# A change to a kernel

A Trainium2 kernel in Tile. Each change is traced through the code before it is run; then its result is given, and at the end why.

## The inputs

From the reference program:

~~~python
D_MODEL = 1024
BATCH = 1
SEQ = 512
DEPTH = 1
ML_HEADS = 4
ML_HEAD_DIM = 128
ML_WIDTH = ML_HEADS * ML_HEAD_DIM
ML_CHUNK = 128
CONV_WIDTH = 4
ATT_Q_HEADS = 8
ATT_KV_HEADS = 2
ATT_HEAD_DIM = 64
ATT_WIDTH = ATT_Q_HEADS * ATT_HEAD_DIM
ATT_KV_WIDTH = ATT_KV_HEADS * ATT_HEAD_DIM
WINDOW = 128
ROPE_THETA = 10000.0
D_MIX = ML_WIDTH + ATT_WIDTH
COL_SIZES = (2 * ML_WIDTH, ML_WIDTH, ML_WIDTH, ML_HEADS, ML_HEADS, ATT_WIDTH, ATT_KV_WIDTH, ATT_KV_WIDTH)
SPLIT_POINTS = tuple(sum(COL_SIZES[:i + 1]) for i in range(len(COL_SIZES) - 1))
D_IN_PROJ = sum(COL_SIZES)
N_GROUPS = 4
EXPERTS_PER_GROUP = 8
N_EXPERTS = N_GROUPS * EXPERTS_PER_GROUP
TOP_K_INNER = 2
D_EXPERT = 256
LN_EPS = 1e-5
ALPHA = (2.0 * DEPTH) ** 0.25
BETA = (8.0 * DEPTH) ** -0.25
kernel_name = "hymba_mlstm_swa_hiermoe_deepnorm"
~~~

The reference program's inputs, by name, type and shape:

~~~text
x: float32 [1, 512, 1024]
w_in: float32 [1, 1024, 2824]
conv_w: float32 [1, 4, 1024]
conv_b: float32 [1, 1024]
mlstm_gate_bias: float32 [1, 2, 4]
mlstm_norm_w: float32 [1, 512]
attn_sinks: float32 [1, 8]
w_out: float32 [1, 1024, 1024]
ln1_w: float32 [1, 1024]
ln1_b: float32 [1, 1024]
w_group_router: float32 [1, 1024, 4]
b_group_router: float32 [1, 4]
w_expert_router: float32 [1, 1024, 32]
b_expert_router: float32 [1, 32]
w_exp_gate: float32 [1, 32, 1024, 256]
w_exp_up: float32 [1, 32, 1024, 256]
w_exp_down: float32 [1, 32, 256, 1024]
ln2_w: float32 [1, 1024]
ln2_b: float32 [1, 1024]
~~~

## The kernel

This version passes the check below. Parts that the changes do not touch are left out, as marked.

~~~python
from itertools import chain
import numpy as np
import concourse.bass as bass
import concourse.tile as tile
from concourse import mybir
from concourse._compat import with_exitstack
from concourse.masks import make_identity
F32 = mybir.dt.float32
F32R = mybir.dt.float32r
BF16 = mybir.dt.bfloat16
F16 = mybir.dt.float16
I32 = mybir.dt.int32
U32 = mybir.dt.uint32
AF = mybir.ActivationFunctionType
OP = mybir.AluOpType
AX = mybir.AxisListType
ENG = mybir.EngineType
T = 512
DM = 1024
NCH = 4
P = 128
DIN = 2824
NE = 32
DE = 256
CAP = 64
NBLK = 48
ALPHA = 2.0 ** 0.25
EPS = 1e-5
BIG = 200000.0
SLOT = 1056
N0, NM, NF, NR = 10, 15, 4, 10
FRONT = {"xc", "rows", "kT", "zt", "conv", "og", "st", "x1"}
XPAIRS = 1
NV = 2
def ap_of(src, offset, dims):
    return bass.AP(tensor=src.tensor, offset=src.offset + offset, ap=dims)
@with_exitstack
def layer_kernel(ctx, tc, x, w_in, conv_w, conv_b, gate_bias, norm_w, sinks, w_out, ln1_w, ln1_b,
# ... lines 39 to 41 left out
    V, A, G, TE, SP = nc.vector, nc.scalar, nc.gpsimd, nc.tensor, nc.sync
    C = ctx.enter_context(tc.tile_pool(name="consts", bufs=1))
    W = ctx.enter_context(tc.tile_pool(name="small", bufs=2))
    PS = ctx.enter_context(tc.tile_pool(name="psum", bufs=1, space=bass.MemoryType.PSUM))
    DR = ctx.enter_context(tc.tile_pool(name="dram", bufs=1, space=bass.MemoryType.DRAM))
    ctx.enter_context(tc.manual_schedule(engines={ENG.SP}))
    pools = {}
    def open_pool(key, n, size, side):
        cm = tc.tile_pool(name=key, bufs=n, side=side, reuse_waits="tile")
        pools[key] = (cm, cm.__enter__(), size)
    def close_pool(key):
        pools.pop(key)[0].__exit__(None, None, None)
    def slot(name, dt=F32, pool=None):
        _, p_, n = pools[pool or ("front" if name in FRONT else "mix")]
        return p_.tile([P, n], dt, tag="s", name=name)
    free = []
    def open_ring(key, n, side):
        open_pool(key, n, DM, side)
        free.extend([key] * n)
    def rslot(name, dt=F32):
        key = free.pop(0)
        return slot(name, dt, key)[:, :DM], key
# ... lines 64 to 68 left out
    def bank(name, n=512, tag="m"):
        return PS.tile([P, n], F32, tag=tag, name=name, bufs={"m": 4, "t": 2, "pj": 2}[tag])
    def show(name, ap):
        if dbg is not None and name in dbg:
            SP.dma_start(dbg[name], ap)
# ... lines 74 to 76 left out
    yd = DR.tile([2 * T, DM], F32, name="yd")
    COLS = [(2048, 264), (2312, 256), (2568, 256)] + [(256 * i, 256) for i in range(8)]
    raws = {}
    def load_w(i):
        c0, n = COLS[i]
        r = []
        for h in range(2):
            t = slot("wraw", pool="wr")[:, :4 * n].rearrange("p (j n) -> p j n", j=4)
            SP.dma_start(t, ap_of(win, h * 512 * DIN + c0, [[DIN, P], [P * DIN, 4], [1, n]]))
            r.append(t)
        raws[i] = r
# ... lines 88 to 94 left out
    ident = C.tile([P, P], F32, name="ident")
    make_identity(nc, ident)
    def bload(t, src, n):
        G.dma_start(t, ap_of(src, 0, [[0, P], [1, n]]))
        return t
    gbias = bload(C.tile([P, 8], F32, name="gbias"), gate_bias, 8)
    def par(*steps):
        steps = list(steps)
        while steps:
            for g in list(steps):
                if next(g, True):
                    steps.remove(g)
    def split(hi, lo, src, eng=V):
        A.activation(hi, src, AF.Copy)
        eng.tensor_tensor(lo, src, hi, op=OP.subtract)
    def mm3(o, lh, ll, rh, rl, start, stop):
        TE.matmul(o, lh, rh, start=start, stop=False)
        TE.matmul(o, ll, rh, start=False, stop=False)
        TE.matmul(o, lh, rl, start=False, stop=stop)
    def rsqrt(o, v, n):
        G.tensor_scalar(o, v, EPS, None, op0=OP.add)
        G.tensor_tensor(o, o, mhalf[:, 0:n], op=OP.pow)
    def ln_apply(xin, st, w, b, xo):
        mv = W.tile([P, 2], F32, name="lnmv")
        V.bn_aggr(mv, st)
        rs = W.tile([P, 1], F32, name="lnrs")
        rsqrt(rs, mv[:, 1:2], 1)
        for h in range(2):
            hs = slice(h * 512, (h + 1) * 512)
            V.scalar_tensor_tensor(xin[:, hs], xin[:, hs], mv[:, 0:1], w[:, hs], op0=OP.subtract,
                                   op1=OP.mult)
            V.scalar_tensor_tensor(xo[:, hs], xin[:, hs], rs, b[:, hs], op0=OP.mult, op1=OP.add)
    xh = [slot("xh", F32R, "xt").rearrange("p (j n) -> p j n", j=2) for _ in range(4)]
    xl = [slot("xl", F32R, "xt").rearrange("p (j n) -> p j n", j=2) for _ in range(4)]
    def x_t(c):
        for g in range(2):
            p_ = bank("xt", tag="t").rearrange("p (j n) -> p j n", j=4)
            for j in range(4):
                k = g * 4 + j
                TE.transpose(p_[:, j], xc[c][:, k * P:(k + 1) * P], ident)
            for h in range(2):
                q = g * 2 + h
                split(xh[q][:, :, c * P:(c + 1) * P], xl[q][:, :, c * P:(c + 1) * P],
                      p_[:, 2 * h:2 * h + 2])
    ws = {}
    def split_w(i):
        raw = raws.pop(i)
        n = COLS[i][1]
        r = []
        for h in range(2):
            hi = slot("wh", F32R, "wr")[:, :4 * n].rearrange("p (j n) -> p j n", j=4)
            lo = slot("wl", F32R, "wr")[:, :4 * n].rearrange("p (j n) -> p j n", j=4)
            split(hi, lo, raw[h])
            r.append((hi, lo))
        ws[i] = r
    def xs_mm(o, i, c):
        for j in range(8):
            hi, lo = ws[i][j // 4]
            cs = slice(c * P, (c + 1) * P)
            mm3(o, xh[j // 2][:, j % 2, cs], xl[j // 2][:, j % 2, cs], hi[:, j % 4], lo[:, j % 4],
                j == 0, j == 7)
# ... lines 156 to 159 left out
    gates = C.tile([P, NCH, 8], F32, name="gates")
    def unit_att(i, c):
        n = COLS[i][1]
        off = [0, 264, 520][i]
        p_ = bank("pj", tag="pj")
        xs_mm(p_[:, :n], i, c)
        if i == 0:
# ... lines 167 to 169 left out
        elif i == 1:
            A.copy(tq[c][:, off:off + n], p_[:, :n])
        else:
            A.copy(tq[c][:, off:648], p_[:, :648 - off])
            A.copy(av[:, c], p_[:, 648 - off:n])
    qk = []
    def qk_of(m):
        return qk[m // 2][:, m % 2]
    def unit_qk(m):
        i, half = 3 + m // 2, m % 2
        if not half:
            qk.append(slot("qk")[:, :DM].rearrange("p (j n) -> p j n", j=2))
        p_ = bank("pj", tag="pj")
        for j in range(8):
            hi, lo = ws[i][j // 4]
# ... lines 185 to 188 left out
        acc, th = cv[:, 0:T], cv[:, T:2 * T]
        A.activation(acc, p_, AF.Identity, bias=cb[:, m:m + 1], scale=cw[:, 3, m:m + 1])
        for j in range(3):
            s = 3 - j
            V.scalar_tensor_tensor(acc[:, s:], p_[:, :T - s], cw[:, j, m:m + 1], acc[:, s:],
                                   op0=OP.mult, op1=OP.add)
        A.activation(th, acc, AF.Tanh, scale=0.5)
        V.scalar_tensor_tensor(qk_of(m), th, 1.0, acc, op0=OP.add, op1=OP.mult)
    va, og = [], []
    def unit_v(i, h):
        hf = i - 7
        if not hf:
            va.append(slot("va")[:, :2 * 516].rearrange("p (c h d) -> p c h d", c=2, h=4))
            V.memset(va[h][:, :, :, 128:129], 1.0)
        p_ = bank("pj", tag="pj").rearrange("p (c n) -> p c n", c=2)
        for a in range(2):
            xs_mm(p_[:, a], i, 2 * h + a)
        A.copy(va[h][:, :, 2 * hf:2 * hf + 2, 0:128], p_.rearrange("p c (h d) -> p c h d", h=2))
    def unit_o(i, h):
        hf = i - 9
        if not hf:
            og.append(slot("og")[:, :DM].rearrange("p (c n) -> p c n", c=2))
        hs = slice(hf * 256, (hf + 1) * 256)
        p_ = bank("pj", tag="pj").rearrange("p (c n) -> p c n", c=2)
        for a in range(2):
            xs_mm(p_[:, a], i, 2 * h + a)
        A.activation(og[h][:, :, hs], p_, AF.Tanh, scale=0.5)
        V.scalar_tensor_tensor(og[h][:, :, hs], og[h][:, :, hs], 1.0,
                               nw[:, None, hs].to_broadcast([P, 2, 256]), op0=OP.add, op1=OP.mult)
    kT = slot("kT")[:, :DM].rearrange("p (v n) -> p v n", v=2)
    attT = []
# ... lines 220 to 242 left out
    def att_t(c):
        s = rq[c]
        if c % 2 == 0:
            attT.append(slot("attT")[:, :DM].rearrange("p (c g n) -> p c g n", c=2, g=4))
        p_ = bank("qt", tag="t").rearrange("p (j n) -> p j n", j=4)
        for j in range(4):
            TE.transpose(p_[:, j], s[:, j * P:(j + 1) * P], ident)
        A.copy(attT[c // 2][:, c % 2], p_)
        p2 = bank("kt", tag="t").rearrange("p (j n) -> p j n", j=4)
        for v in range(2):
            TE.transpose(p2[:, v], s[:, 512 + v * P:512 + (v + 1) * P], ident)
        A.copy(kT[:, :, c * P:(c + 1) * P], p2[:, 0:2])
    def att_s(c, v):
        if v == 0:
            pr[c] = slot("pr")[:, :DM].rearrange("p (h n) -> p h n", h=8)
            den[c] = W.tile([P, 5, 8], F32, name="den")
# ... lines 259 to 261 left out
        for a in range(2):
            for b in range(2):
                h = 4 * v + 2 * a + b
                rows = slice(64 * b, 64 * b + 64)
                o = pe[b][:, a] if c else pe[b][:, a, 1]
                TE.matmul(o, attT[c // 2][rows, c % 2, h // 2], kT[rows, v, k0:(c + 1) * P], start=True, stop=True)
        smv = sm.rearrange("p (a b) n -> p b a n", b=2)
        for b in range(2):
            if c:
                A.copy(smv[:, b], pe[b][:, :, 0])
            else:
                G.memset(smv[:, b], -1e30)
        for b in range(2):
            V.copy_predicated(smv[:, b], ktri[:, None].to_broadcast([P, 2, P]), pe[b][:, :, 1])
        d = den[c]
        hs = slice(4 * v, 4 * v + 4)
# ... lines 278 to 281 left out
        for h in range(4 * v, 4 * v + 4):
            A.activation(pr[c][:, h], pr[c][:, h], AF.Exp, bias=d[:, 2, h:h + 1], scale=0.125,
                         accum_out=d[:, 4, h:h + 1])
        A.activation(d[:, 3, hs], d[:, 3, hs], AF.Exp)
        V.tensor_add(d[:, 4, hs], d[:, 4, hs], d[:, 3, hs])
        V.reciprocal(d[:, 4, hs], d[:, 4, hs])
        for h in range(4 * v, 4 * v + 4):
            A.activation(pr[c][:, h], pr[c][:, h], AF.Copy, scale=d[:, 4, h:h + 1])
    pT = {}
    def att_p(c, v):
        p_ = bank("pt", tag="t").rearrange("p (h n) -> p h n", h=4)
        for h in range(4):
            TE.transpose(p_[:, h], pr[c][:, 4 * v + h], ident)
        t = slot("pT")[:, :DM].rearrange("p (t h n) -> p t h n", t=2, h=4)
        pT[c, v] = t
        V.tensor_mul(t[:, 1], p_, triu[:, None].to_broadcast([P, 4, P]))
        if c:
            V.tensor_mul(t[:, 0], p_, kprev[:, None].to_broadcast([P, 4, P]))
    def att_o(c):
        p_ = bank("av")
        for t in ((0, 1) if c else (1,)):
            for v in range(2):
                TE.matmul(p_[64 * v:64 * v + 64], av[:, c - 1 + t, 64 * v:64 * v + 64],
                          pT[c, v][:, t].rearrange("p h n -> p (h n)"),
                          start=(t == 0 or c == 0), stop=(t == 1))
        A.copy(attT[c // 2][:, c % 2], p_.rearrange("p (g n) -> p g n", g=4))
# ... lines 308 to 313 left out
    mcol = C.tile([P, 4], F32, name="mcol")
    tok = C.tile([P, 4, NCH, 4], F32, name="tok")
    dec = C.tile([P, NCH, 4], F32, name="dec")
    V.memset(mcol, 0.0)
    def gates_lf():
        f = gates[:, :, 4:8]
        u = W.tile([P, NCH, 4], F32, name="glf")
        V.scalar_tensor_tensor(u, f, -1.0, f, op0=OP.mult, op1=OP.min)
        A.activation(u, u, AF.Exp)
        A.activation(u, u, AF.Ln, bias=1.0)
        V.scalar_tensor_tensor(lfp[:, :, 0:4], f, 0.0, u, op0=OP.min, op1=OP.subtract)
        V.tensor_copy(ip[:, :, 0:4], gates[:, :, 0:4])
    def gates_rows():
        l2 = lfp.rearrange("p c h -> p (c h)")
        p_ = bank("gr", tag="t")
        TE.matmul(p_[:, 0:P], l2, triu, start=True, stop=True)
        TE.matmul(p_[:, P:2 * P], ip.rearrange("p c h -> p (c h)"), ident, start=True, stop=False)
        TE.matmul(p_[:, P:2 * P], l2, ntriu, start=False, stop=True)
        ab, ta = row[0], row[1]
        V.tensor_copy(ab, p_[:, 0:P])
# ... lines 334 to 336 left out
        for c in range(NCH - 1):
            r = slice(32 * c, 32 * c + 4)
            V.scalar_tensor_tensor(mcol[32 * c + 32:32 * c + 36, 0:1], cm[r, P - 1:P], mcol[r, 0:1],
                                   ab[r, P - 1:P], op0=OP.max, op1=OP.add)
        V.tensor_scalar(cm, cm, mcol[:, 0:1], None, op0=OP.max)
        V.tensor_scalar(mcol[:, 1:2], cm[:, P - 1:P], -1.0, None, op0=OP.mult)
        V.tensor_tensor(ab, ab, cm, op=OP.add)
        A.activation(row[3], cm, AF.Exp, bias=mcol[:, 0:1], scale=-1.0)
        A.activation(row[4], ab, AF.Exp, scale=-1.0)
        A.activation(row[5], ta, AF.Exp, bias=mcol[:, 1:2])
        A.activation(mcol[:, 2:3], mcol[:, 0:1], AF.Exp, bias=mcol[:, 1:2])
        V.tensor_scalar(cm, cm, -1.0, None, op0=OP.mult)
    def gates_tok():
        p_ = bank("gt", tag="t").rearrange("p (q n) -> p q n", q=4)
        for q, r in enumerate((1, 3, 4, 5)):
            TE.transpose(p_[:, q], row[r], ident)
        V.tensor_copy(tok, p_.rearrange("p q (c h) -> p q c h", c=NCH)[:, :, :, 0:4])
        V.tensor_scalar(tok[:, 3], tok[:, 3], 0.25 * 128.0 ** -0.5, None, op0=OP.mult)
        p2 = bank("gd", tag="t")
        TE.matmul(p2[:, 0:P], mcol[:, 2:3].to_broadcast([P, P]), ident, start=True, stop=True)
        V.tensor_copy(dec, p2[:, 0:P].rearrange("p (c h) -> p c h", c=NCH)[:, :, 0:4])
    st = {}
    hml = {}
    def ml_w(c):
        p_ = bank("mw").rearrange("p (h n) -> p h n", h=4)
        TE.matmul(p_, identb, negm[:, None].to_broadcast([P, 4, P]), start=True, stop=False)
        for h in range(4):
            r = 32 * c + h
            TE.matmul(p_[:, h], ident[:, r:r + 1].to_broadcast([P, P]), row[2], start=False, stop=h == 3)
        st[c] = slot("st")[:, :DM].rearrange("p (t h n) -> p t h n", t=2, h=4)
        for h in range(4):
            A.activation(st[c][:, 0, h], p_[:, h], AF.Exp, bias=tok[:, 0, c, h:h + 1])
    def ml_s(c):
        p_ = bank("ms").rearrange("p (h n) -> p h n", h=4)
        cs = slice(c * P, (c + 1) * P)
        for h in range(4):
            TE.matmul(p_[:, h], qk_of(4 + h)[:, cs], qk_of(h)[:, cs], start=True, stop=True)
        V.scalar_tensor_tensor(st[c][:, 0], p_, 0.25 * 128.0 ** -0.5, st[c][:, 0], op0=OP.mult,
                               op1=OP.mult)
        if c < NCH - 1:
            p2 = bank("mk", tag="t").rearrange("p (h n) -> p h n", h=4)
            for h in range(4):
                TE.transpose(p2[:, h], qk_of(4 + h)[:, cs], ident)
            for h in range(4):
                A.activation(st[c][:, 1, h], p2[:, h], AF.Copy, scale=tok[:, 3, c, h:h + 1])
    def ml_n(c):
        cs = slice(c * P, (c + 1) * P)
# ... lines 384 to 388 left out
        sm = W.tile([P, 4, 4], F32, name="mls")
        for g in range(2):
            pi = bank("ni")[:, 0:258].rearrange("p (h d) -> p h d", h=2)
            for a in range(2):
                h = 2 * g + a
                TE.matmul(pi[:, a], st[c][:, 0, h], vc[:, h], start=True, stop=True)
            if c:
                pc = bank("nc")[:, 0:258].rearrange("p (h d) -> p h d", h=2)
                for a in range(2):
                    h = 2 * g + a
                    TE.matmul(pc[:, a], qk_of(h)[:, cs], cst[:, h], start=True, stop=True)
                for a in range(2):
                    h = 2 * g + a
                    A.activation(num[:, h], pc[:, a], AF.Copy, scale=tok[:, 1, c, h:h + 1])
                V.tensor_add(num[:, 2 * g:2 * g + 2], num[:, 2 * g:2 * g + 2], pi)
            else:
                A.copy(num[:, 2 * g:2 * g + 2], pi)
        V.scalar_tensor_tensor(sm[:, 0], num[:, :, 128], -1.0, num[:, :, 128], op0=OP.mult, op1=OP.max)
# ... lines 407 to 409 left out
        bs = W.tile([P, 4, 6], F32, name="mlb")
        mv = W.tile([P, 4, 2], F32, name="mlmv")
# ... lines 412 to 418 left out
    def ml_g(c):
        hc = hml[c // 2][:, c % 2].rearrange("p h d -> p (h d)")
        V.tensor_mul(hc, hc, og[c // 2][:, c % 2])
    def ml_c(c):
        vc = va[c // 2][:, c % 2]
        for g in range(2):
            pu = bank("nu")[:, 0:258].rearrange("p (h d) -> p h d", h=2)
            for a in range(2):
                h = 2 * g + a
                TE.matmul(pu[:, a], st[c][:, 1, h], vc[:, h], start=True, stop=True)
            for a in range(2):
                h = 2 * g + a
                if c:
                    V.scalar_tensor_tensor(cst[:, h], cst[:, h], dec[:, c, h:h + 1], pu[:, a],
                                           op0=OP.mult, op1=OP.add)
                else:
                    V.tensor_copy(cst[:, h], pu[:, a])
    def part(e, i):
        src = (w_gate, w_up, w_down)[i // 2][0]
        a = src[e] if isinstance(e, int) else src[bass.ds(e, 1)].rearrange("o k n -> (o k) n")
        a = a.rearrange("(p j) n -> p j n", p=P)
        return a[:, i - 4] if i >= 4 else a[:, 4 * (i % 2):4 * (i % 2) + 4]
    def load_part(e, i):
        t, key = rslot("we")
        keys.append(key)
        if i < 4:
            t = t.rearrange("p (j n) -> p j n", j=4)
        SP.dma_start(t, part(e, i))
        return t
    keys = []
    def release(p, down):
        free.extend(keys[12 * p + 8:12 * p + 12] if down else keys[12 * p:12 * p + 8])
    loads = [(p, i, b) for p in range(16) for i in range(6) for b in range(2)]
    pairs = {p: ([], []) for p in range(16)}
    def prefetch(n):
        while loads and n > 0:
            p, i, b = loads.pop(0)
            pairs[p][b].append(load_part(2 * p + b, i))
            n -= 1
    def load_pair(es):
        r = ([], [])
        for i in range(6):
            for b in range(2):
                r[b].append(load_part(es[b], i))
        return r
    def need(i):
        if i not in raws:
            load_w(i)
        split_w(i)
    with tc.manual_schedule(engines={ENG.PE, ENG.DVE, ENG.Activation}):
        x_t(0)
        need(0)
# ... lines 471 to 475 left out
    identb = C.tile([P, P], BF16, name="identb")
    G.tensor_copy(identb, ident)
    onesb = C.tile([P, P], BF16, name="onesb")
    G.memset(onesb, 1.0)
    def tri(name, mult, op, dt=F32, val=1.0, fill=0.0):
        t = C.tile([P, P], F32, name=name) if dt == F32 else W.tile([P, P], F32, name="trif", bufs=1)
        G.memset(t, val)
        G.affine_select(t, t, pattern=[[mult, P]], compare_op=op, fill=fill, base=0,
                        channel_multiplier=-mult)
        if dt == F32:
            return t
        u = C.tile([P, P], dt, name=name)
        G.tensor_copy(u, t)
        return u
    sink = bload(C.tile([P, 8], F32, name="sink"), sinks, 8)
# ... lines 491 to 495 left out
    cw = C.tile([P, 4, 8], F32, name="cw")
    for j in range(4):
        G.dma_start(cw[:, j], ap_of(conv_w, j * DM, [[1, P], [P, 8]]))
    cb = C.tile([P, 8], F32, name="cb")
# ... lines 500 to 504 left out
    ntriu = C.tile([P, P], F32, name="ntriu")
    G.tensor_scalar(ntriu, triu, -1.0, None, op0=OP.mult)
    kprev = C.tile([P, P], F32, name="kprev")
    G.tensor_scalar(kprev, triu, -1.0, 1.0, op0=OP.mult, op1=OP.add)
    nw = bload(csn[:, 512:1024], norm_w, 512)
    G.tensor_scalar(nw, nw, 0.5, None, op0=OP.mult)
    rw = C.tile([P, 8, 36], F32, name="rw")
    G.dma_start(rw[:, :, 0:4], ap_of(w_gr, 0, [[4, P], [4 * P, 8], [1, 4]]))
    G.dma_start(rw[:, :, 4:36], ap_of(w_er, 0, [[32, P], [32 * P, 8], [1, 32]]))
    rb = C.tile([P, 36], F32, name="rb")
    G.dma_start(rb[:, 0:4], ap_of(b_gr, 0, [[0, P], [1, 4]]))
    G.dma_start(rb[:, 4:36], ap_of(b_er, 0, [[0, P], [1, 32]]))
    mhalf = C.tile([P, 4], F32, name="mhalf")
    G.memset(mhalf, -0.5)
    iot = C.tile([P, 2 * P], F32, name="iot")
    G.iota(iot, pattern=[[1, 2 * P]], base=0, channel_multiplier=0, allow_small_or_imprecise_dtypes=True)
    iot64 = C.tile([P, 7], F32, name="iot64")
    G.iota(iot64, pattern=[[64, 7]], base=64, channel_multiplier=0, allow_small_or_imprecise_dtypes=True)
    destc = C.tile([P, NCH, 2], F32, name="destc")
    G.iota(destc, pattern=[[P, NCH], [T, 2]], base=1, channel_multiplier=1,
           allow_small_or_imprecise_dtypes=True)
    zt = slot("zt")[:, :DM]
    G.memset(zt, 0.0)
# ... lines 528 to 554 left out
    for u, (i, f, a) in enumerate(units):
        if 3 <= u < 11:
            SP.dma_start(yd[(u - 3) * P:(u - 2) * P], zt)
        if i not in ws:
            need(i)
        f(*a)
        for t in fill.pop(u, []):
            t[0](*t[1:])
    assert not fill
    prefetch(N0)
    wo = w_out[0]
    wos = {}
    def load_wo(kt):
        t = slot("wo", pool="wr")[:, :DM]
        if kt < 4:
            SP.dma_start(t, wo[kt * P:(kt + 1) * P])
        else:
            for v in range(2):
                SP.dma_start(t[64 * v:64 * v + 64], ap_of(wo, (512 + v * 256 + (kt - 4) * 64) * DM,
                                                          [[DM, 64], [1, DM]]))
        pool = "wr" if kt >= 4 else "xt"
        hi = slot("woh", F32R, pool)[:, :DM]
        lo = slot("wol", F32R, pool)[:, :DM]
        split(hi, lo, t, V if kt >= 4 else G)
        wos[kt] = (hi, lo)
    x1, x1h, x1l, amh, mlm, pys = [], [], [], {}, {}, {}
    def pair_of(d, c, name):
        if c // 2 not in d:
            d[c // 2] = [slot(name, F32R)[:, :DM].rearrange("p (c k n) -> p c k n", c=2, k=4)
                         for _ in range(2)]
        return [t[:, c % 2] for t in d[c // 2]]
    def att_split(c):
        hi, lo = pair_of(amh, c, "ams")
        split(hi, lo, attT[c // 2][:, c % 2])
    def ml_split(c):
        p_ = bank("mt", tag="t").rearrange("p (h n) -> p h n", h=4)
        for h in range(4):
            TE.transpose(p_[:, h], hml[c // 2][:, c % 2, h], ident)
        hi, lo = pair_of(mlm, c, "mls")
        split(hi, lo, p_)
    def out_mm(c, att, halves=(0, 1)):
        hi, lo = pair_of(amh if att else mlm, c, "")
        if att:
            pys[c] = [bank("py", tag="pj" if c == 2 else "m") for _ in range(2)]
        for h in halves:
            hs = slice(h * 512, (h + 1) * 512)
            for k in range(4):
                wh, wl = wos[4 * att + k]
                mm3(pys[c][h], hi[:, k], lo[:, k], wh[:, hs], wl[:, hs], bool(att) and k == 0,
                    not att and k == 3)
    def vec(name, src, t=None):
        t = slot(name)[:, :DM] if t is None else t
        SP.dma_start(t, ap_of(src, 0, [[0, P], [1, DM]]))
        return t
    ohs = C.tile([P, NCH, NE], BF16, name="ohs")
    rsc = slot("rsc")
    oh = rsc[:, 768:1024].rearrange("p (c k e) -> p c k e", c=NCH, k=2)
    rank = C.tile([P, NCH, 2], F32, name="rank")
    idf = C.tile([P, NCH, 2], F32, name="idf")
    cola = C.tile([P, NCH, 2], F32, name="cola")
    cwt = C.tile([P, NCH, 2], F32, name="cwt")
    gl8s = [C.tile([P, 8], F32, name=f"gl8{i}") for i in range(NCH)]
# ... lines 617 to 619 left out
    def norm_a(c, halves=(0, 1)):
        xc_ = x1[c]
        if c not in n1:
            n1[c] = (W.tile([P, 2, 6], F32, name="lnst"), W.tile([P, 4], F32, name="lnmv"))
        s6, mv = n1[c]
        for h in halves:
            hs = slice(h * 512, (h + 1) * 512)
            V.scalar_tensor_tensor(xc_[:, hs], xc_[:, hs], ALPHA, pys[c][h], op0=OP.mult, op1=OP.add)
            V.bn_stats(s6[:, h], xc_[:, hs])
        if 1 in halves:
            V.bn_aggr(mv[:, 0:2], s6)
            rsqrt(mv[:, 2:3], mv[:, 1:2], 1)
    def norm_b(c):
# ... lines 633 to 636 left out
        for h in range(2):
            hs = slice(h * 512, (h + 1) * 512)
            if c < NV:
                A.activation(xc_[:, hs], xc_[:, hs], AF.Identity, bias=mv[:, 3:4], scale=mv[:, 2:3])
                G.tensor_mul(xc_[:, hs], xc_[:, hs], l1w[:, hs])
                G.tensor_add(xc_[:, hs], xc_[:, hs], l1b[:, hs])
            else:
                V.scalar_tensor_tensor(xc_[:, hs], xc_[:, hs], mv[:, 0:1], l1w[:, hs], op0=OP.subtract,
                                       op1=OP.mult)
                yield
                V.scalar_tensor_tensor(xc_[:, hs], xc_[:, hs], mv[:, 2:3], l1b[:, hs], op0=OP.mult,
                                       op1=OP.add)
                yield
        show(f"x1{c}", xc_)
    def x1_split(c):
        v = x1[c].rearrange("p (q j) -> p j q", j=8)
        x1h.append(slot("x1h", F32R)[:, :DM].rearrange("p (j q) -> p j q", j=8))
        x1l.append(slot("x1l", F32R)[:, :DM].rearrange("p (j q) -> p j q", j=8))
        split(x1h[c], x1l[c], v, G)
    xts = {}
    def route_t(c):
        xt = slot("x1T")[:, :DM].rearrange("p (j n) -> p j n", j=8)
        xts[c] = xt
        for g in range(2):
            p_ = bank("rt", tag="t").rearrange("p (j n) -> p j n", j=4)
            for j in range(4):
                k = 4 * g + j
                TE.transpose(p_[:, j], x1[c][:, k * P:(k + 1) * P], ident)
            A.copy(xt[:, 4 * g:4 * g + 4], p_)
    pls = {}
    def route_m(c):
        pls[c] = bank("lg")
        for j in range(8):
            TE.matmul(pls[c][:, 0:36], xts[c][:, j], rw[:, j], start=j == 0, stop=j == 7)
    rds = {}
    def route_d(c):
        lg = W.tile([P, 36], F32, name="lg", bufs=4)
# ... lines 674 to 678 left out
        gm = W.tile([P, 8], F32, name="gm", bufs=4)
        gi = W.tile([P, 8], U32, name="gi")
# ... lines 681 to 684 left out
        r = W.tile([P, 12], F32, name="rr", bufs=4)
        V.tensor_copy(r[:, 3:4], gi[:, 0:1])
        yield
        og_ = W.tile([P, 4], F32, name="ohg")
# ... lines 689 to 693 left out
        ev = W.tile([P, 8], F32, name="ev", bufs=4)
        ix = W.tile([P, 8], U32, name="ix")
# ... lines 696 to 707 left out
    def route_w(c):
# ... lines 709 to 711 left out
        ex = W.tile([P, 4], F32, name="rex")
# ... lines 713 to 717 left out
        yield
        V.tensor_scalar(r[:, 9:10], r[:, 8:9], 1.0, None, op0=OP.add)
        yield
        V.reciprocal(r[:, 9:10], r[:, 9:10])
# ... lines 722 to 728 left out
    def route_r(c):
        pk = bank("rk")
        TE.matmul(pk[:, 0:NE], stril, ohs[:, c], start=True, stop=c == 0)
        for b in range(c):
            TE.matmul(pk[:, 0:NE], onesb, ohs[:, b], start=False, stop=b == c - 1)
        t2 = W.tile([P, 2, NE], F32, name="rkt")
        V.tensor_mul(t2, oh[:, c], pk[:, None, 0:NE].to_broadcast([P, 2, NE]))
        yield
        V.tensor_reduce(rank[:, c], t2, axis=AX.X, op=OP.add)
        yield
        V.scalar_tensor_tensor(cola[:, c], idf[:, c], float(CAP), rank[:, c], op0=OP.mult, op1=OP.add)
        yield
        u = W.tile([P, 2], F32, name="over")
# ... lines 742 to 745 left out
    def hot_tiles():
        return slot("ohr", F32R)[:, :DM].rearrange("p (c s) -> p c s", c=NCH)
    def hot(o, c, col):
        V.tensor_scalar(o[:, c], iot, col[:, 0:1], None, op0=OP.is_equal)
        yield
        V.scalar_tensor_tensor(o[:, c], iot, col[:, 1:2], o[:, c].bitcast(F32), op0=OP.is_equal, op1=OP.add)
        yield
    def pick(p_, j2, o, c, g, n=2):
        for s, w in enumerate((x1h, x1l)):
            TE.matmul(p_[:, j2, 0:P * n], w[c][:, 2 * g + j2], o[:, c, 0:P * n], start=c == 0 and s == 0 and j2 == 0,
                      stop=c == NCH - 1 and s == 1 and j2 == 1)
    def pick_out(xs, p_, g, n=2):
        d = xs[g // 2][:, 2 * (g % 2):2 * (g % 2) + 2, 0:P * n]
        if g % 2:
            V.tensor_copy(d, p_[:, :, 0:P * n])
        else:
            A.copy(d, p_[:, :, 0:P * n])
    def xs_tiles():
        return [slot("xs")[:, :DM].rearrange("p (j n) -> p j n", j=4) for _ in range(2)]
    def hots(p):
        o, steps = hots_of(p)
        par(steps)
        return o
    def hots_of(p):
        ts = hot_tiles()
        def steps():
            t = W.tile([P, 8], F32, name="pcol")
            V.tensor_scalar(t, cola.rearrange("p c k -> p (c k)") if p < 16 else q[:, 6], -float(P * p),
                            None, op0=OP.add)
            yield
            for c in range(NCH):
                yield from hot(ts, c, t[:, 2 * c:2 * c + 2])
        return ts, steps()
    def pairs_x(o, n):
        xs = xs_tiles()
        for g in range(4):
            p_ = bank("xp", tag="t").rearrange("p (j n) -> p j n", j=2)
            for j in range(2):
                for c in range(NCH):
                    pick(p_, j, o, c, g, n)
            pick_out(xs, p_, g, n)
        return xs
    oh0 = None
    def first_hot(c):
        nonlocal oh0
        if c == 0:
            oh0 = hot_tiles()
        return hot(oh0, c, cola[:, c])
    xp0 = []
    def first_pick(c):
        if c == 0:
            xp0.extend(bank("xp", tag=t).rearrange("p (j n) -> p j n", j=2) for t in ("pj", "pj", "m", "m"))
        for g in range(4):
            for j in range(2):
                pick(xp0[g], j, oh0, c, g)
    NP = 16 + XPAIRS
    def pair_gu(xs, b, wa, wb):
        pg = bank("pg")
        for u in range(2):
            for j in range(8):
                for ab, w in enumerate((wa, wb)):
                    TE.matmul(pg[64 * ab:64 * ab + 64, 256 * u:256 * u + 256],
                              xs[j // 4][:, j % 4, P * b + 64 * ab:P * b + 64 * ab + 64], w[2 * u + j // 4][:, j % 4],
                              start=j == 0, stop=j == 7)
        return pg
    def pair_h(pg):
        h = W.tile([P, DE], F32, name="hid")
        A.activation(h, pg[:, 0:256], AF.Silu)
        V.tensor_mul(h, h, pg[:, 256:512])
        return h
    def dn_t(h):
        ph = bank("ph", tag="t")[:, 0:256].rearrange("p (j n) -> p j n", j=2)
        hv = h.rearrange("p (q j) -> p j q", j=2)
        for j in range(2):
            TE.transpose(ph[:, j], hv[:, j], ident)
        ht = W.tile([P, DE], F32, name="ht").rearrange("p (j n) -> p j n", j=2)
        V.tensor_copy(ht, ph)
        return ht
    def dn_mm(ht, wt):
        py = [bank("yo"), bank("yo")]
        for j in range(2):
            for ab in range(2):
                w = wt(ab, 4 + j)
                for u in range(2):
                    TE.matmul(py[u][64 * ab:64 * ab + 64], ht[:, j, 64 * ab:64 * ab + 64],
                              w[:, 512 * u:512 * u + 512], start=j == 0, stop=j == 1)
        return py
    def put(ys, si):
        G.indirect_dma_start(out=yd[:, :], out_offset=bass.IndirectOffsetOnAxis(ap=si, axis=0),
                             in_=ys, in_offset=None, bounds_check=2 * T - 1, oob_is_err=False)
    def scaled(py, cs, ys=None):
        ys = slot("ys")[:, :DM] if ys is None else ys
        A.activation(ys[:, 0:512], py[0], AF.Copy, scale=cs)
        V.tensor_scalar(ys[:, 512:1024], py[1], cs, None, op0=OP.mult)
        return ys
    def finish(py, si, cs, ys=None):
        put(scaled(py, cs, ys), si)
    def held(*w):
        return lambda ab, i: w[ab][i]
    q = C.tile([P, 7, 8], F32, name="slq")
    rk8 = rank.rearrange("p c k -> p (c k)")
    id8 = idf.rearrange("p c k -> p (c k)")
    idxs = C.tile([P, NBLK // 2], I32, name="idxs")
    eid = C.tile([1, 16], I32, name="eid")
    more = C.tile([1, 2], I32, name="more")
    xcn = C.tile([NE, 10], F32, name="xcn")
    xi = C.tile([P, NE], F32, name="xi")
    xb = C.tile([P, NE], F32, name="xb")
    tv = C.tile([P, 2, NBLK // 2], F32, name="tv")
    cws = C.tile([P, NBLK // 2], F32, name="cws")
    tabs = []
    def slots_a():
        pn = bank("cnt")
        for c in range(NCH):
            TE.matmul(pn[0:NE, 0:1], ohs[:, c], onesb[:, 0:1], start=c == 0, stop=c == NCH - 1)
        V.tensor_copy(xcn[:, 8:9], pn[0:NE, 0:1])
        yield
        V.tensor_scalar(xcn[:, 0:7], iot64[0:NE], xcn[:, 8:9], None, op0=OP.is_lt)
        yield
        V.tensor_reduce(xcn[:, 9:10], xcn[:, 0:7], axis=AX.X, op=OP.add)
        yield
    def slots_b():
# ... lines 868 to 872 left out
        xcb = xcn[:, 9:10].to_broadcast([NE, P])
        TE.matmul(px[:, 0:NE], xcb, triu[0:NE, 0:NE], start=True, stop=True)
        V.tensor_copy(xi, px[:, 0:NE])
        yield
        TE.matmul(px[:, 64:64 + NE], xcb, ident[0:NE, 0:NE], start=True, stop=True)
        V.tensor_sub(xb, xi, px[:, 64:64 + NE])
        yield
# ... lines 880 to 882 left out
        yield
        V.tensor_reduce(q[:, 0], tmp, axis=AX.X, op=OP.add)
        yield
        V.tensor_tensor(tmp[:, :, 0:7], rk8[:, :, None].to_broadcast([P, 8, 7]),
                        iot64[:, None].to_broadcast([P, 8, 7]), op=OP.is_ge)
        yield
        V.tensor_reduce(q[:, 1], tmp[:, :, 0:7], axis=AX.X, op=OP.add)
        yield
        V.scalar_tensor_tensor(q[:, 2], q[:, 1], -64.0, rk8, op0=OP.mult, op1=OP.add)
        yield
        V.scalar_tensor_tensor(q[:, 3], q[:, 1], 31.0, q[:, 0], op0=OP.add, op1=OP.add)
        yield
        V.tensor_sub(q[:, 3], q[:, 3], id8)
# ... lines 896 to 901 left out
        yield
        V.scalar_tensor_tensor(q[:, 6], q[:, 3], float(CAP), q[:, 2], op0=OP.mult, op1=OP.add)
        yield
        V.tensor_tensor(ohr, iot[:, None, 0:CAP].to_broadcast([P, 8, CAP]),
# ... lines 906 to 913 left out
    def slots_c():
# ... lines 915 to 923 left out
        V.tensor_scalar(tv[:, 1], tv[:, 0], 0.0, BIG, op0=OP.is_equal, op1=OP.mult)
        V.scalar_tensor_tensor(tv[:, 1], tv[:, 0], -1.0, tv[:, 1], op0=OP.add, op1=OP.add)
        V.tensor_copy(idxs, tv[:, 1])
        ecm = rsc[0:1, 256:768].rearrange("p (a e) -> p a e", a=16)
        V.tensor_tensor(ecm, xi[0:1, None].to_broadcast([1, 16, NE]),
                        iot[0:1, 0:16, None].to_broadcast([1, 16, NE]), op=OP.is_le)
        ef = C.tile([1, 20], F32, name="ef")
        V.tensor_reduce(ef[:, 0:16], ecm, axis=AX.X, op=OP.add)
        V.tensor_scalar(eid, ef[:, 0:16], float(NE - 1), None, op0=OP.min)
        V.tensor_scalar(ef[:, 16:17], xi[0:1, NE - 1:NE], 0.5, 0.25, op0=OP.mult, op1=OP.add)
        V.tensor_copy(more[:, 0:1], ef[:, 16:17])
        V.tensor_scalar(more[:, 1:2], xi[0:1, NE - 1:NE], 2.0 * XPAIRS + 0.5, None, op0=OP.is_gt)
# ... lines 936 to 942 left out
    for c in range(NCH):
        x1.append(slot("x1")[:, :DM])
        G.tensor_copy(x1[c][:, 0:1], attT[1][:, 1, 0, 0:1])
        SP.dma_start(x1[c], x2[c * P:(c + 1) * P])
    l1w, l1b = vec("l1w", ln1_w), vec("l1b", ln1_b)
    for h in range(2):
        show(f"att{h}", attT[h].rearrange("p c g n -> p (c g n)"))
# ... lines 950 to 965 left out
    prefetch(NR)
    xs = xs_tiles()
    with tc.manual_schedule(engines={ENG.PE, ENG.DVE, ENG.Pool}):
        route_t(0)
        out_mm(2, 0)
# ... lines 971 to 998 left out
        for g in range(4):
            pick_out(xs, xp0[g], g)
        par(slots_a())
        pg = pair_gu(xs, 0, *pairs[0])
        hn, steps = hots_of(2)
        par(slots_b(), *[route_w(c) for c in range(NCH)], steps)
        hs01 = [pair_h(pg)]
        hs01.append(pair_h(pair_gu(xs, 1, *pairs[1])))
        slots_c()
    close_pool("front")
    close_pool("xt")
    open_ring("ring2", 8 + NF, "right")
    prefetch(8 + NF)
    for n, t in (("idxs", idxs), ("eid", eid), ("cwt", cwt), ("idf", idf), ("rank", rank)):
        show(n, t)
    tokc = C.tile([P, 4], F32, name="tokc")
    for k in range(2):
        t, d = tokc[:, 2 * k:2 * k + 1], tv[:, 0, 15 + k:16 + k]
        V.tensor_scalar(t, d, T + 0.5, -float(T), op0=OP.is_gt, op1=OP.mult)
        V.scalar_tensor_tensor(t, d, -1.0, t, op0=OP.add, op1=OP.add)
        V.tensor_scalar(tokc[:, 2 * k + 1:2 * k + 2], t, -2.0 * P, None, op0=OP.add)
    ys01 = [scaled(dn_mm(dn_t(hs01[p]), held(*pairs[p])), cws[:, p:p + 1]) for p in range(2)]
    xs = pairs_x(hn, 2)
    for d in range(2):
        for p in range(2):
            release(p, d > 0)
    prefetch(24)
    hn = hots(4)
    for p in range(2):
        put(ys01[p], idxs[:, p:p + 1])
    prev = None
    for p in range(2, 16):
        release(p, False)
        if p > 2:
            release(p - 1, True)
        if p + 2 < 16:
            while loads and free:
                prefetch(1)
        elif p == 14:
            pairs[16] = load_pair([SP.value_load(eid[0:1, k:k + 1], min_val=0, max_val=NE - 1)
                                   for k in range(2)])
        wa, wb = pairs.pop(p)
        h = pair_h(pair_gu(xs, p % 2, wa, wb))
        if prev:
            ht = dn_t(prev[0])
        if p % 2:
            xs = pairs_x(hn, min(2, NP - p - 1))
            if p + 3 < NP:
                hn = hots(p + 3)
        if prev:
            finish(dn_mm(ht, held(*prev[1:])), idxs[:, p - 1:p], cws[:, p - 1:p])
        prev = (h, wa, wb)
    release(15, False)
    release(15, True)
    def base(c):
        z = rslot("xa")[0]
        G.tensor_add(z.rearrange("p (q j) -> p j q", j=8), x1h[c].bitcast(F32), x1l[c].bitcast(F32))
        return z
    def tail_loads():
        ya = []
        for c in range(NCH):
            ya.append([rslot("ya")[0] for _ in range(2)])
            for k in range(2):
                SP.dma_start(ya[c][k], yd[k * T + c * P:k * T + (c + 1) * P])
        return ya
    def halves(f):
        for h in range(2):
            f(h, slice(h * 512, (h + 1) * 512))
    def add_y(z, y):
        halves(lambda h, hs: V.scalar_tensor_tensor(z[:, hs], z[:, hs], ALPHA, y[0][:, hs], op0=OP.mult, op1=OP.add))
        halves(lambda h, hs: V.tensor_add(z[:, hs], z[:, hs], y[1][:, hs]))
    zb = {}
    def comb_z(c, z):
        zb[c] = [bank("zc", tag=("pj", "m", "m", "t")[c]) for _ in range(2)]
        halves(lambda h, hs: TE.matmul(zb[c][h], ident, z[:, hs], start=True, stop=False))
    def comb_y(c, k):
        oh2, yh, yl = held_y[k]
        for t in (yh, yl):
            halves(lambda h, hs: TE.matmul(zb[c][h], oh2[:, c * P:(c + 1) * P], t[:, hs], start=False,
                                           stop=k == 1 and t is yl))
    def norm_out(c, z):
        p_ = zb[c]
        s6 = W.tile([P, 2, 6], F32, name="lnst")
        halves(lambda h, hs: V.bn_stats(s6[:, h], p_[h]))
        mv = W.tile([P, 4], F32, name="lnmv")
        V.bn_aggr(mv[:, 0:2], s6)
        rsqrt(mv[:, 2:3], mv[:, 1:2], 1)
        V.tensor_scalar(mv[:, 3:4], mv[:, 2:3], mv[:, 0:1], -1.0, op0=OP.mult, op1=OP.mult)
        for h in range(2):
            hs = slice(h * 512, (h + 1) * 512)
            A.activation(z[:, hs], p_[h], AF.Identity, bias=mv[:, 3:4], scale=mv[:, 2:3])
            V.tensor_mul(z[:, hs], z[:, hs], l2[0][:, hs])
            G.tensor_add(z[:, hs], z[:, hs], l2[1][:, hs])
        SP.dma_start(o2[c * P:(c + 1) * P], z)
    def keep(k, py):
        oh2 = rslot("oh2", F32R)[0][:, 0:T]
        for i in range(2):
            V.tensor_scalar(oh2[:, 256 * i:256 * i + 256], iot, tokc[:, 2 * k + i:2 * k + i + 1], None,
                            op0=OP.is_equal)
        yh, yl = rslot("yh", F32R)[0], rslot("yl", F32R)[0]
        cs = cws[:, 15 + k:16 + k]
        def part_(u, us):
            A.activation(yh[:, us], py[u], AF.Copy, scale=cs)
            V.scalar_tensor_tensor(yl[:, us], py[u], cs, yh[:, us], op0=OP.mult, op1=OP.subtract)
        halves(part_)
        held_y.append((oh2, yh, yl))
    held_y = []
    l2 = [vec("l2", w, rslot("l2")[0]) for w in (ln2_w, ln2_b)]
    xa = [base(c) for c in range(NCH)]
    ya = tail_loads()
    keep(0, dn_mm(dn_t(prev[0]), held(*prev[1:])))
    wa, wb = pairs.pop(16)
    pg = pair_gu(xs, 0, wa, wb)
    for c in range(2):
        add_y(xa[c], ya[c])
    comb_z(0, xa[0])
    comb_y(0, 0)
    keep(1, dn_mm(dn_t(pair_h(pg)), held(wa, wb)))
    comb_y(0, 1)
    for c in range(NCH):
        if c:
            if c > 1:
                add_y(xa[c], ya[c])
            comb_z(c, xa[c])
            comb_y(c, 0)
            comb_y(c, 1)
        norm_out(c, xa[c])
    dcol = C.tile([P, 8], F32, name="dcol")
    def dyn_pair(it):
        ig = W.tile([P, 1], I32, name="dig")
        V.tensor_copy(ig, idxs[:, bass.ds(it + 16, 1)])
        cs = W.tile([P, 1], F32, name="dcs")
        V.tensor_copy(cs, cws[:, bass.ds(it + 16, 1)])
        V.tensor_scalar(dcol, dcol, -float(P), None, op0=OP.add)
        es = [SP.value_load(eid[0:1, bass.ds(it * 2 + i, 1)], min_val=0, max_val=NE - 1)
              for i in range(2)]
        o = hot_tiles()
        for c in range(NCH):
            par(hot(o, c, dcol[:, 2 * c:2 * c + 2]))
        xd = pairs_x(o, 1)
        wd = [rslot("wd")[0] for _ in range(2)]
        def dload(ab, i):
            w = wd[ab]
            SP.dma_start(w.rearrange("p (j n) -> p j n", j=4) if i < 4 else w, part(es[ab], i))
            return w
        pg = bank("pg")
        for u in range(2):
            for g in range(2):
                for ab in range(2):
                    w = dload(ab, 2 * u + g).rearrange("p (j n) -> p j n", j=4)
                    for j in range(4):
                        TE.matmul(pg[64 * ab:64 * ab + 64, 256 * u:256 * u + 256],
                                  xd[g][:, j, 64 * ab:64 * ab + 64], w[:, j], start=g + j == 0,
                                  stop=g + j == 4)
        finish(dn_mm(dn_t(pair_h(pg)), dload), ig, cs, xd[0].rearrange("p j n -> p (j n)"))
    free.extend(["ring0"] * N0 + ["ring1"] * NR + ["ring2"] * (8 + NF))
    nmore = nc.values_load(more[0:1, 1:2], min_val=0, max_val=1)
    with tc.For_i(0, nmore, 1):
        V.tensor_scalar(dcol, q[:, 6], -float(P * (NP - 1)), None, op0=OP.add)
        nx = nc.values_load(more[0:1, 0:1], min_val=0, max_val=8)
        with tc.For_i(XPAIRS, nx, 1) as it:
            dyn_pair(it)
        xa = [base(c) for c in range(NCH)]
        ya = tail_loads()
        for c in range(NCH):
            add_y(xa[c], ya[c])
            comb_z(c, xa[c])
            comb_y(c, 0)
            comb_y(c, 1)
            norm_out(c, xa[c])
    close_pool("ring2")
    close_pool("ring1")
    close_pool("mix")
    close_pool("ring0")
_INS = ["x", "w_in", "conv_w", "conv_b", "mlstm_gate_bias", "mlstm_norm_w", "attn_sinks", "w_out",
        "ln1_w", "ln1_b", "w_group_router", "b_group_router", "w_expert_router", "b_expert_router",
        "w_exp_gate", "w_exp_up", "w_exp_down", "ln2_w", "ln2_b"]
def rope_tables():
    half = 32
    inv = (np.float32(10000.0) ** (-np.arange(half, dtype=np.float32) / np.float32(half))).astype(np.float32)
    ang = np.arange(T, dtype=np.float32)[:, None] * inv[None, :]
    c, s = np.cos(ang).astype(np.float32), np.sin(ang).astype(np.float32)
    return (np.ascontiguousarray(np.concatenate([c, c], 1)),
            np.ascontiguousarray(np.concatenate([-s, s], 1)))
def kernel(**inputs):
    import concourse.bacc as bacc
    from concourse.bass_utils import run_bass_kernel_spmd
    nc = bacc.Bacc("TRN2", target_bir_lowering=False, num_devices=1)
    arrays, args = {}, []
    named = [(n, np.ascontiguousarray(inputs[n])) for n in _INS]
    named += list(zip(("rope_cos", "rope_sin"), rope_tables()))
    for name, a in named:
        arrays[f"in_{name}"] = a
        args.append(nc.dram_tensor(f"in_{name}", a.shape, mybir.dt.from_np(a.dtype),
                                   kind="ExternalInput").ap())
    args.append(nc.dram_tensor("out_0", (1, T, DM), F32, kind="ExternalOutput").ap())
    with tile.TileContext(nc) as tc:
        layer_kernel(tc, *args)
    r = run_bass_kernel_spmd(nc, [arrays], core_ids=[0])
    return r.results[0]["out_0"]
~~~

## The check

Each version is built for the chip and then run in the instruction-level simulator with its race detector on. The run must end, and the outputs must be finite and agree with the reference within bounds. A version can fail by a data race, a semaphore race, a deadlock, NaN or inf, wrong values, a read of memory that it has not written, or a refusal by the build. The simulator fills memory that was never written with NaN and refuses most reads of bytes that still belong to an earlier tile. Tile gives a tile its slot at its first write; tiles of one tag take their slots in the order in which the code first writes them, while other ready work may be reordered; a deadlock over slots is found when the kernel is built. The race detector takes semaphore waits and drains, with what follows from them, as order. Queue order serves between TensorE's matmuls and transposes, except in the row-tile case below; on another engine it does not order a compute instruction's write after an earlier compute instruction's read, whatever the distance. It also counts as data races, when nothing orders them, two engines on one PSUM bank and 32-partition quadrant, reads included; two matmuls from different row tiles of one tiling mode into one bank and quadrant; and two Pool instructions in which different Q7 cores both read or both write the same 16 partitions, the cores being counted from each operand's start partition. A wait on an engine's compute instruction covers its earlier compute instructions. Most reads of SBUF or PSUM bytes last written under another tensor's name are refused, padding included.

## Change 1, to the kernel above

~~~diff
--- before.py
+++ after.py
@@ -1053,6 +1053,7 @@
     def base(c):
         z = rslot("xa")[0]
         G.tensor_add(z.rearrange("p (q j) -> p j q", j=8), x1h[c].bitcast(F32), x1l[c].bitcast(F32))
+        A.activation(z, z, AF.Copy, scale=ALPHA)
         return z
     def tail_loads():
         ya = []
@@ -1064,13 +1065,16 @@
     def halves(f):
         for h in range(2):
             f(h, slice(h * 512, (h + 1) * 512))
-    def add_y(z, y):
-        halves(lambda h, hs: V.scalar_tensor_tensor(z[:, hs], z[:, hs], ALPHA, y[0][:, hs], op0=OP.mult, op1=OP.add))
-        halves(lambda h, hs: V.tensor_add(z[:, hs], z[:, hs], y[1][:, hs]))
+    def add_y(eng, z, y):
+        halves(lambda h, hs: eng.tensor_add(z[:, hs], z[:, hs], y[:, hs]))
     zb = {}
     def comb_z(c, z):
-        zb[c] = [bank("zc", tag=("pj", "m", "m", "t")[c]) for _ in range(2)]
-        halves(lambda h, hs: TE.matmul(zb[c][h], ident, z[:, hs], start=True, stop=False))
+        if c not in zb:
+            zb[c] = [bank("zc", tag=("pj", "m", "m", "t")[c]) for _ in range(2)]
+            first = True
+        else:
+            first = False
+        halves(lambda h, hs: TE.matmul(zb[c][h], ident, z[:, hs], start=first, stop=False))
     def comb_y(c, k):
         oh2, yh, yl = held_y[k]
         for t in (yh, yl):
@@ -1108,21 +1112,35 @@
     ya = tail_loads()
     keep(0, dn_mm(dn_t(prev[0]), held(*prev[1:])))
     wa, wb = pairs.pop(16)
-    pg = pair_gu(xs, 0, wa, wb)
-    for c in range(2):
-        add_y(xa[c], ya[c])
-    comb_z(0, xa[0])
-    comb_y(0, 0)
-    keep(1, dn_mm(dn_t(pair_h(pg)), held(wa, wb)))
-    comb_y(0, 1)
-    for c in range(NCH):
-        if c:
-            if c > 1:
-                add_y(xa[c], ya[c])
-            comb_z(c, xa[c])
-            comb_y(c, 0)
-            comb_y(c, 1)
-        norm_out(c, xa[c])
+    with tc.manual_schedule(engines={ENG.PE, ENG.DVE, ENG.Pool}):
+        h = pair_h(pair_gu(xs, 0, wa, wb))
+        ht = dn_t(h)
+        comb_z(0, xa[0])
+        comb_y(0, 0)
+        comb_z(3, xa[3])
+        comb_y(3, 0)
+        keep(1, dn_mm(ht, held(wa, wb)))
+        add_y(G, xa[1], ya[1][0])
+        comb_z(0, ya[0][0])
+        comb_z(0, ya[0][1])
+        comb_y(0, 1)
+        add_y(V, xa[1], ya[1][1])
+        comb_z(1, xa[1])
+        comb_y(1, 0)
+        comb_y(1, 1)
+        norm_out(0, xa[0])
+        add_y(V, xa[2], ya[2][0])
+        add_y(V, xa[2], ya[2][1])
+        comb_z(2, xa[2])
+        comb_y(2, 0)
+        comb_y(2, 1)
+        norm_out(1, xa[1])
+        comb_z(3, ya[3][0])
+        comb_z(3, ya[3][1])
+        comb_y(3, 1)
+        norm_out(2, xa[2])
+        norm_out(3, xa[3])
+    zb.clear()
     dcol = C.tile([P, 8], F32, name="dcol")
     def dyn_pair(it):
         ig = W.tile([P, 1], I32, name="dig")
@@ -1161,8 +1179,8 @@
         xa = [base(c) for c in range(NCH)]
         ya = tail_loads()
         for c in range(NCH):
-            add_y(xa[c], ya[c])
-            comb_z(c, xa[c])
+            for t in (xa[c], *ya[c]):
+                comb_z(c, t)
             comb_y(c, 0)
             comb_y(c, 1)
             norm_out(c, xa[c])
~~~

### Trace

1. The diff, hunk by hunk.
- `base`: adds `A.activation(z, z, AF.Copy, scale=ALPHA)` in place on the ring tile "xa", [128, 1024] fp32.
- `add_y`: takes an engine and one addend, and drops the ALPHA multiply.
- `comb_z`: allocates `zb[c]` (tags "pj", "m", "m", "t", two banks each) only on the first call; `start=first`.
- Static tail: reordered inside `tc.manual_schedule(engines={ENG.PE, ENG.DVE, ENG.Pool})`; touches PSUM tags "m" (4 slots), "t" (2), "pj" (2), pool W tags "hid", "ht", "lnst", "lnmv"; `zb.clear()` follows.
- Dynamic tail: `comb_z` is called on `xa[c]`, `ya[c][0]`, `ya[c][1]`.

2. Is ALPHA applied once? Before, `add_y` formed z·ALPHA + y[0] + y[1]. Now `base` scales z once. Chunks 0 and 3 sum `xa`, `ya[c][0]`, `ya[c][1]` through identity matmuls; chunk 1 has `add_y(G, xa[1], ya[1][0])` and `add_y(V, xa[1], ya[1][1])` before `comb_z(1, xa[1])`; chunk 2 has both `add_y(V, ...)` before `comb_z(2, xa[2])`. Each chunk receives every term exactly once. The dynamic tail calls `base` again, so it scales as well.

3. Who writes z before the new activation? `G.tensor_add(z.rearrange("p (q j) -> p j q", j=8), ...)` covers 8 × 128 = 1024 columns under the name "xa". The activation is SBUF to SBUF, fp32, with an immediate scale, and Tile derives the Pool to ScalarE wait from the tile's access history. ScalarE is outside the manual set, and the call stands before the block. Nothing unwritten is read here.

4. Accumulation flags. Chunk 0: `comb_z(0, xa[0])` has `start=True` on both banks; `comb_y(0, 0)` has `stop=k == 1 and t is yl` false; the two `comb_z(0, ya[0][k])` calls find 0 in `zb`, so `start=False`; `comb_y(0, 1)` stops on `yl`. Each `zb[c][h]` is 512 fp32, one full bank, 128 partitions. The Trainium skill, page "PSUM — Partial Sum Buffer", states that a first matmul clears the written-bits only of its own bank and that later ones add where the bit is set. No other group writes these banks while they are live, so the sums accumulate. Chunk 3 follows the same pattern.

5. `held_y` indices. `keep(0, ...)` stands before the block, so `comb_y(0, 0)` and `comb_y(3, 0)` find `held_y[0]`. `keep(1, ...)` precedes the first `comb_y(0, 1)`. Both lookups succeed at trace time.

6. Tag "t", two slots. Does `comb_z(3, xa[3])` get both? Earlier holders: the "ph" of `dn_t(prev[0])`, read by `V.tensor_copy(ht, ph)` before the block, and the "ph" of `ht = dn_t(h)`. In the block the transposes into "ph" and the VectorE copy out of it come before `comb_z(3, ...)` in code order. The copy needs an "ht" slot (W, `bufs=2`): the previous "ht" tiles were read by `dn_mm` calls that stand earlier. So both "ph" tiles release, and `zb[3][0]`, `zb[3][1]` take the two slots. After that, the block has no further `bank(..., tag="t")`: `dn_mm(ht, ...)` uses the `ht` already made, which is why `dn_t` was lifted above. The slots stay held until `norm_out(3, ...)`, and the next "t" user is `pairs_x` in the dynamic loop, after it.

7. Tag "m", four slots, in order of first write.
- `py` of `keep(0)`: two slots, released after `A.activation(yh[:, us], py[u], ...)` and the VectorE subtract.
- `pg`: third slot, released after `V.tensor_mul(h, h, pg[:, 256:512])`.
- `py` of `keep(1)`: two slots; fourth slot plus one released above.
- `zb[1]`: two slots. Live at that time at worst: `py` of `keep(1)`. 2 + 2 = 4.
- `zb[2]`: two slots. `zb[1]` is live until `norm_out(1, ...)`, which comes after `comb_z(2, ...)`. It therefore needs the slots of `keep(1)`'s `py`. Their readers, in `part_`, stand far earlier, on ScalarE and VectorE, and depend on `dn_mm`, `cws` and the ring tiles `yh`, `yl`. 2 + 2 = 4 again.
The count never passes four, and each release precedes its reuse in every engine's code order.

8. Tag "pj": `zb[0]` takes both slots. The last printed holders, `xp0[0]` and `xp0[1]`, were read by `pick_out` before the expert loop. No other "pj" tile appears before `norm_out(0, ...)`.

9. Does the forced order on VectorE, Pool and TensorE close a cycle? The kernel's uses suggest code order per listed engine. A slot wait is the only way a wait could point forward in code order here, and steps 6 to 8 show none for PSUM. W tags: `norm_out` takes "lnst" and "lnmv" with two slots each; call 2 reuses those of call 0, whose last readers are `V.bn_aggr` and the activations with `mv`, all inside call 0. Ring tiles: the `rslot` calls keep their order (l2, xa, ya, `keep(0)`, `keep(1)`) and count, 2 + 4 + 8 + 3 + 3 = 20. The loop over `free` stops refilling at p = 14, and the releases before it are untouched. One lifetime grows: `ya[3]` lives until `comb_z(3, ya[3][1])`, with no later ring allocation in the block.

10. In-place hazards. `norm_out(0, xa[0])` writes z by `A.activation(z[:, hs], p_[h], ...)`; the earlier reader of z is the TensorE `comb_z`. The activation waits on `comb_y(0, 1)` through `p_[h]`, and a wait on an engine's compute instruction covers its earlier compute instructions. In `norm_out`, `V.bn_stats` reads `p_[h]` before ScalarE does, ordered through `mv`. `add_y(G, ...)` has three SBUF fp32 operands starting at partition 0, legal for Pool, with each core on its own 16 partitions. The following VectorE add on `xa[1]` is a tracked read after write. `ya` tiles are fully written by `SP.dma_start(ya[c][k], yd[...])` before TensorE reads them as fp32 moving operands of 512 columns against fp32 `ident`.

11. Open groups in parallel. While `zb[0]` and `zb[3]` are open, `dn_mm` writes 64-partition halves of "m" banks with K = 128 rows: column tiles, in other banks. All matmuls into the "zc" banks use the full 128 rows, so TensorE queue order serves.

12. Dynamic tail. `zb.clear()` makes the first `comb_z(c, xa[c])` allocate fresh banks with `start=True`; the body is traced once, so c = 0 to 3 each allocate once. Per chunk the group closes and `norm_out` reads it before the next. c = 3 takes "t" after the "ph" of `dyn_pair` has been copied out.

13. Weighing. No fault was found in values, flags or slot counts; fp32 summation in PSUM changes rounding only. The riskiest new access is `comb_z(3, xa[3])` holding both "t" banks across `keep(1)`, closed by `ht = dn_t(h)` standing before it; next is `zb[2]`, closed by the release in `part_`. The residual risk is a slot deadlock under the manual schedule. The forecast is a pass.

Verdict before the run: it passes the check (chance of passing: 85 in 100).

### Result

The version deadlocked.

~~~text
DeadlockException: Deadlock detected!
Tile yl_4952 (needed by I-4954, InstTensorScalarPtr from kernel.py::1106) is waiting for a slot of tag 's' of pool 'ring1' (bufs=10); all of that tag's slots are held by l2_4901, l2_4903, we_4709, we_4711, xa_4905, xa_4908, xa_4911, xa_4914, ya_4917, ya_4918.
If the tiles on a line above must be live at the same time, raise bufs= for their tag or give some of them another tag.
  line 1213, in kernel: with tile.TileContext(nc) as tc:
~~~

## Trying a fix

The message says that `yl_4952`, written by I-4954 in `part_`, finds all 10 slots of `ring1` held. Counting back from the `ya` tiles, it is the `yl` of `keep(0)`. Following `free`, the holders are both `l2`, four `xa`, the two `ya[0]` tiles and two `we` tiles, the last down parts of pair 16. The old `add_y(xa[0], ya[0])` freed `ya[0]` without `yl`. The change reads `ya[0]` in `comb_z(0, ya[0][0])` and `comb_z(0, ya[0][1])`, behind `comb_y(0, 0)` in TensorE's fixed order, and that reads `yl`. The down parts' `dn_mm` also stands behind it, and `l2` and `xa` last until `norm_out`. A repair can free `ya[0]` first. Placing its reads after `pair_gu`, ahead of `pair_h`, also keeps them independent of VectorE work behind I-4954.

~~~diff
--- before.py
+++ after.py
@@ -1114,7 +1114,10 @@
     wa, wb = pairs.pop(16)
     with tc.manual_schedule(engines={ENG.PE, ENG.DVE, ENG.Pool}):
-        h = pair_h(pair_gu(xs, 0, wa, wb))
+        pg = pair_gu(xs, 0, wa, wb)
+        comb_z(0, xa[0])
+        comb_z(0, ya[0][0])
+        comb_z(0, ya[0][1])
+        h = pair_h(pg)
         ht = dn_t(h)
-        comb_z(0, xa[0])
         comb_y(0, 0)
         comb_z(3, xa[3])
@@ -1122,6 +1125,4 @@
         keep(1, dn_mm(ht, held(wa, wb)))
         add_y(G, xa[1], ya[1][0])
-        comb_z(0, ya[0][0])
-        comb_z(0, ya[0][1])
         comb_y(0, 1)
         add_y(V, xa[1], ya[1][1])
~~~

The two `ya[0]` slots now come free without any `held_y` tile. They serve the first `yl` and the second `oh2`; the two down-weight slots serve the second `yh` and `yl` after `dn_mm`, so `ring1` closes at exactly 10. `zb[0]` holds only the `pj` banks, and its sum keeps its terms. The other `ya` tiles fall in `ring2`, where 8 tail tiles and 4 weights make 12. The risk left is a hidden later deadlock or an unseen ordering rule at the block's edge. Chance of passing: 84 in 100.

The patched version passed the check.

The run confirms that reading `ya[0]` ahead of `comb_y(0, 0)` removes the deadlock; the patched version was not run on a chip. The patch cures the fault for the check. It gives up having `dn_t` and `keep(1, ...)` ahead of the wait for `ya[0]`. "Counting back from the `ya` tiles" is false: 4952 lies after 4917. The replay of `free` rests partly on left-out lines. The repeated `release(15, False)` still needs mending.

## Why change 1 failed

The message states the rule: a tile waits until one of its tag's `bufs=10` slots is released. So, for each tile beyond the count, some holder has to be releasable without it.

What protected these lines before was that `add_y(xa[c], ya[c])` ran on VectorE, under no manual schedule, and needed no `yl`. `release(15, False)` after the loop repeats the loop's own release, so `free` offered more entries than vacant slots in both versions.

On a chip. The build stops while the instructions are being ordered, so no program exists and nothing reaches a chip.

The trace in hindsight. Step 9 went wrong: "the `rslot` calls keep their order ... and count, 2 + 4 + 8 + 3 + 3 = 20". The count is right, but it was never set against the slots vacant in each ring. Nor did the step see that the last four of these tiles take their keys from the repeated `release(15, False)`.

"A slot wait is the only way a wait could point forward in code order" named the right danger, but only PSUM and W tags were then tested for it.

"One lifetime grows: `ya[3]`" is false. The readers of `ya[0]` moved behind `comb_y(0, 0)` too.

"Stops refilling at p = 14" hid that `load_pair` takes 12 entries there, whose tiles are partly still live in the tail.

Step 13's "No fault was found in values, flags or slot counts" rested, for slots, on PSUM and W alone. The PSUM counts of steps 6 to 8 hold, and the patched version leaves them as they are.

To carry over. When a change moves a tile's last reader later or puts a block under a manual schedule, count the live tiles per pool and tag against `bufs`, replaying any hand-kept free list. For each tile beyond the count, name the holder that releases without depending on it.
